# A change to a kernel

A Trainium2 kernel in raw Bass. Each change is traced through the code before it is run; then its result is given, and at the end why.

## The inputs

From the reference program:

~~~python
D_MODEL = 2048
BATCH = 1
SEQ = 128
DEPTH = 1
DEC_BATCH = 1
DEC_SEQ = 512
PAST_LEN = 256
GRID_W = 64
N_HEADS = 16
Q_LORA = 512
KV_LORA = 256
D_NOPE = 128
D_ROPE = 64
D_V = 128
ROPE_FREQS = D_ROPE // 4
ROPE_BASE = 10000.0
Q_BLOCK = 128
GM_WIDTH = 2048
GM_GROUPS = 8
GM_GC = GM_WIDTH // GM_GROUPS
CHUNK = 128
N_EXPERTS = 16
D_FF_EXPERT = D_MODEL // 2
EC_FACTOR = 2
IN_SPLITS = (Q_LORA, KV_LORA, D_ROPE, GM_WIDTH, GM_WIDTH, D_MODEL, D_MODEL)
IN_WIDTH = sum(IN_SPLITS)
EPS = 1e-6
kernel_name = "hybrid_mla_gmlp_ec_diffusion_step"
_drawn_inputs = setup_inputs
def setup_inputs(seed: int = 0) -> dict:
    key = jax.random.key(seed)
    ks = jax.random.split(key, 32)
    f = jnp.float32
    nrm = lambda k, shape, s: jax.random.normal(k, shape, f) * s
    L, D, H = DEPTH, D_MODEL, N_HEADS
    return {
        'x_prompt': nrm(ks[0], (BATCH, SEQ, D), 1.0),
        'x_sample': nrm(ks[1], (DEC_BATCH, DEC_SEQ, D), 1.0),
        'c': nrm(ks[2], (DEC_BATCH, D), 1.0),
        'cache_ckv': nrm(ks[3], (DEC_BATCH, L, PAST_LEN, KV_LORA), 1.0),
        'cache_krope': nrm(ks[4], (DEC_BATCH, L, PAST_LEN, D_ROPE), 1.0),
        'c_ctx': nrm(ks[5], (D,), 1.0),
        'g_attn': 1.0 + nrm(ks[6], (L, D), 0.02),
        'g_ffn': 1.0 + nrm(ks[7], (L, D), 0.02),
        'w_ada': nrm(ks[8], (L, D, 6 * D), 0.5 * D ** -0.5),
        'b_ada': nrm(ks[9], (L, 6 * D), 0.02),
        'w_in': nrm(ks[10], (L, D, IN_WIDTH), D ** -0.5),
        'g_qa': 1.0 + nrm(ks[11], (L, Q_LORA), 0.02),
        'w_qb': nrm(ks[12], (L, Q_LORA, H * (D_NOPE + D_ROPE)), Q_LORA ** -0.5),
        'g_kv': 1.0 + nrm(ks[13], (L, KV_LORA), 0.02),
        'w_uk': nrm(ks[14], (L, KV_LORA, H, D_NOPE), KV_LORA ** -0.5),
        'w_uv': nrm(ks[15], (L, KV_LORA, H, D_V), KV_LORA ** -0.5),
        'w_o_mla': nrm(ks[16], (L, H * D_V, D), (H * D_V) ** -0.5),
        'g_sgu': 1.0 + nrm(ks[17], (L, GM_WIDTH), 0.02),
        'w_s': nrm(ks[18], (L, GM_GROUPS, CHUNK, CHUNK), CHUNK ** -0.5),
        'b_s': 1.0 + nrm(ks[19], (L, GM_GROUPS, CHUNK), 0.02),
        'w_o_gm': nrm(ks[20], (L, GM_WIDTH, D), GM_WIDTH ** -0.5),
        'w_out': nrm(ks[21], (L, D, D), D ** -0.5),
        'w_router': nrm(ks[22], (L, D, N_EXPERTS), D ** -0.5),
        'w_e1': nrm(ks[23], (L, N_EXPERTS, D, D_FF_EXPERT), D ** -0.5),
        'w_e3': nrm(ks[24], (L, N_EXPERTS, D, D_FF_EXPERT), D ** -0.5),
        'w_e2': nrm(ks[25], (L, N_EXPERTS, D_FF_EXPERT, D), D_FF_EXPERT ** -0.5),
        'g_final': 1.0 + nrm(ks[26], (D,), 0.02),
    }
def setup_inputs(seed=0):
    import zlib
    import numpy as np
    out = dict(_drawn_inputs(seed))
    spreads = {}
    factors = {'cache_ckv': 8.0,
     'cache_krope': 8.0,
     'g_attn': 2.893,
     'g_ffn': 8.0,
     'g_qa': 8.0,
     'w_qb': 2.703,
     'g_kv': 2.708,
     'w_uk': 3.105,
     'g_sgu': 8.0,
     'b_s': 8.0,
     'g_final': 2.896}
    for name, (base, spread) in spreads.items():
        noise = np.random.default_rng([zlib.crc32(name.encode()), seed]).standard_normal(out[name].shape)
        drawn = base * np.exp(spread * noise) if base else spread * noise
        out[name] = __import__('jax').numpy.asarray(drawn.astype(out[name].dtype))
    for name, factor in factors.items():
        out[name] = (out[name] * factor).astype(out[name].dtype)
    return out
~~~

## The kernel

This version passes the check below. Parts that the changes do not touch are left out, as marked.

~~~python
from contextlib import ExitStack
import numpy as np
import concourse.bass as bass
from concourse import mybir
ALU = mybir.AluOpType
ACT = mybir.ActivationFunctionType
AX = mybir.AxisListType
F32 = mybir.dt.float32
F32R = mybir.dt.float32r
U32 = mybir.dt.uint32
P = 128
D = 2048
KT = D // P
N_CTX, N_LAT = 128, 512
N_TOK = N_CTX + N_LAT
TT = N_TOK // P
N_PAST = 256
Q_LORA, KV_LORA, D_ROPE = 512, 256, 64
HEADS, D_NOPE, D_V = 16, 128, 128
# ... lines 20 to 27 left out
NC = 512
KG = 4
PIECE = KG * NC
EPS = 1e-6
KEYT = (N_TOK + N_PAST) // P
N_KEY = KEYT * P
LAT_KEYS = N_KEY - N_CTX
SM_SCALE = float(D_NOPE + D_ROPE) ** -0.5
# ... lines 36 to 41 left out
        self.hi, self.split, self.used = sem(f"{name}_hi"), sem(f"{name}_split"), sem(f"{name}_used")
        self.n_stage, self.n_w = n_stage, n_w
class Map:
    def __init__(self, nc, at):
        self.nc, self.at = nc, at
    def new(self, name, shape, dtype):
        size = 4 * int(np.prod(shape[1:]))
        t = self.nc.alloc_sbuf_tensor_at(name, list(shape), dtype, offset=self.at)
        self.at += (size + 31) // 32 * 32
        assert self.at <= SBUF_TO, (name, self.at)
        return t
# ... lines 53 to 55 left out
    def sem(name):
        made.append(nc.alloc_semaphore(name))
        return made[-1]
# ... lines 59 to 65 left out
def piece_hi(act, st, n, slot, uses, dst, src):
    act.wait_ge(st.landed[slot], 16 * uses)
    act.wait_ge(st.used, n + 1)
    act.activation(dst, src, ACT.Copy).then_inc(st.hi, 1)
# ... lines 70 to 72 left out
def product(pe, out, x_hi, x_lo, w_hi, w_lo, first, last):
    pe.matmul(out, x_hi, w_hi, start=first, stop=False)
    pe.matmul(out, x_hi, w_lo, start=False, stop=False)
    return pe.matmul(out, x_lo, w_hi, start=False, stop=last)
# ... lines 77 to 81 left out
def dense_piece(pe, st, n, g, wslot, W, x_hi, x_lo, acc, acc_ready, acc_free, evacuated, width=NC):
# ... lines 83 to 99 left out
def phase_front(nc, M, I, W, O):
    m = Map(nc, M.phase_at)
    hT_at = m.at
    M.hT_hi = m.new("hT_hi", [P, KT, N_TOK], F32R)
    M.hT_lo = m.new("hT_lo", [P, KT, N_TOK], F32R)
    M.hT_end = m.at
# ... lines 106 to 115 left out
    M.qk_at = m.at
# ... lines 117 to 133 left out
    M.qaT_hi, M.qaT_lo = (m.new(f"qaT_{h}", [P, KG, N_TOK], F32R) for h in ("hi", "lo"))
    m.at = kr_at
    M.krT_hi, M.krT_lo = (m.new(f"krT_{h}", [P, N_KEY], F32R) for h in ("hi", "lo"))
# ... lines 137 to 139 left out
    table = m.new("rope_rows_sb", [P, TT, 2 * D_ROPE], F32)
    m = Map(nc, M.hT_end)
    xT = m.new("xT", [P, KT, N_TOK], F32)
    M.wv_at = m.at = kr_at + 2 * 4 * N_KEY
# ... lines 144 to 148 left out
    one = m.new("one_col", [P, 2, 32], F32)
# ... lines 150 to 156 left out
    draw = [Map(nc, at).new(f"w_raw{b}", [P, PIECE], F32) for b, at in enumerate((W.hi_at + 8 * PIECE, W.lo_at + 8 * PIECE))]
    acc = [W.stage[:, 2 + r, :] for r in range(2)]
    part = Map(nc, W.at)
    M.hw_raw = [part.new(f"hw_raw{n}", [P, split_width(n) + (0 if n else 2 * HW_V)], F32) for n in range(2)]
    M.hw_hi, M.hw_lo = (part.new(f"hw_{h}", [P, 2, HW_K + HW_N + HW_R], F32R) for h in ("hi", "lo"))
# ... lines 162 to 168 stand in the diff
    W_CHUNK = {c: c - 2 + 4 if c < GU else c - 6 if c < GA else c - 2 for c in range(2, N_CH)}
    BLOCKS = 4
    ADA2_AT = [n for n in range(2 * KG, KG * N_CH - KG) if n not in (2 * KG + 1, 2 * KG + 3)]
    ADA2_AT = sorted(ADA2_AT + [n for n in range(10 * KG, KG * N_CH) if n % KG == 3 and n != 55][:BLOCKS * KT - len(ADA2_AT)])
    assert len(ADA2_AT) == BLOCKS * KT
    with ExitStack() as ctx:
        sem = phase_semaphores(ctx, nc, M)
# ... lines 176 to 186 left out
        d_in, d_hi, d_split, d_used = [sem("in_landed0"), sem("in_landed1")], sem("in_hi"), sem("in_split"), sem("in_used")
        acc_ready, acc_free = sem("in_acc_ready"), sem("in_acc_free")
        b_landed, b_acc, b_sum, b_row = [sem("ada2_in0"), sem("ada2_in1")], sem("ada2_acc"), sem("ada2_sum"), sem("ada2_row")
        st_sem = [M.pool_sem(f"in_store{t}") for t in range(TT)]
        b_in, mod_out = M.pool_sem("i_b_in"), M.pool_sem("i_mod_out")
        consts, consts2, past_in = M.pool_sem("qk_consts"), M.pool_sem("gm_consts"), M.pool_sem("past_in")
        ctx_out, gv_in, back_in = M.pool_sem("ctx_out"), M.pool_sem("gv_in"), M.pool_sem("qk_back_in")
        q_out, kv_out = [M.pool_sem(f"q_out{b}") for b in range(3)], [M.pool_sem(f"kv_out{b}") for b in range(2)]
        g_out = [M.pool_sem(f"gm_out{t}") for t in range(TT)]
        M.front_stored = [(st_sem[t], 16 * n_stores(N_CH)) for t in range(TT)] + [(mod_out, 64 * BLOCKS)]
        q_sq, q_var, q_std, q_inv, q_hat, q_tr, q_hi, q_lo = (sem(f"q_{n}") for n in ("sq", "var", "std", "inv", "hat", "tr", "hi", "lo"))
        k_sq, k_var, k_std, k_inv, k_hat, k_tr, k_hi, k_lo = (sem(f"k_{n}") for n in ("sq", "var", "std", "inv", "hat", "tr", "hi", "lo"))
        rot_part, rot = sem("k_rot_part"), sem("k_rot")
        g_sq, g_sum, g_var, g_std, g_inv, g_hat, g_mm, g_mix, g_tr, g_ev = (
            sem(f"gm_{n}") for n in ("sq", "sum", "var", "std", "inv", "hat", "mm", "mix", "tr", "ev"))
# ... lines 202 to 212 left out
        def _(sp):
# ... lines 214 to 217 left out
            def load_ada(n):
                if n >= 4:
                    sp.wait_ge(a_used, n - 3)
                sp.dma_start(W.stage[:, n % 4, :], I["w_ada1"][n // A1, n % A1]).then_inc(a_in[n % 4], 16)
            def load_in(n):
                if n >= 2:
                    sp.wait_ge(d_split, n - 1)
# ... lines 225 to 227 left out
            def load_ada2(n):
# ... lines 229 to 232 left out
                sp.dma_start(W.stage[:, n % 2, :], I["w_ada2"][n // KT, n % KT]).then_inc(b_landed[n % 2], 16)
# ... lines 234 to 249 left out
            for n in range(KG, KG * N_CH):
                load_in(n)
                for i, at in enumerate(ADA2_AT):
                    if at == n:
                        load_ada2(i)
# ... lines 255 to 260 stand in the diff
            pool.wait_ge(ident0, 1)
            pool.affine_select(out=M.ident[:], in_=M.ident[:], compare_op=ALU.not_equal, fill=1.0, base=0,
                               pattern=[[-1, P]], channel_multiplier=1).then_inc(ident_ok, 1)
            pool.memset(one[:], 0.0).then_inc(one0, 1)
            pool.wait_ge(one0, 1)
            pool.memset(one[:, 0, 0:1], 1.0).then_inc(one_ok, 1)
            pool.memset(one[:, 1, 1:2], 1.0).then_inc(one_ok, 1)
# ... lines 268 to 304 left out
            pool.wait_ge(rot, 2)
# ... lines 306 to 340 left out
            for c in range(GA, N_CH):
                if c == N_CH - 1:
                    mod_store(3)
                    pool.wait_ge(d_used, KG * c + 2)
                    pool.dma_start(M.ckvT_hi[:], M.kvT_hi_d[:, 0:2, :]).then_inc(M.kv_in, 16)
                    pool.wait_ge(d_used, KG * c + 3)
                    pool.dma_start(M.ckvT_lo[:], M.kvT_lo_d[:, 0:2, :]).then_inc(M.kv_in, 16)
# ... lines 348 to 352 left out
        def _(act):
            def norm(t):
# ... lines 355 to 357 left out
                act.activation(square[:], x_row[t % 3][:], ACT.Square, accum_out=st[:, 0, t:t + 1]).then_inc(x_sq, 1)
                act.wait_ge(x_var, t + 1)
                act.activation(st[:, 2, t:t + 1], st[:, 1, t:t + 1], ACT.Sqrt).then_inc(x_std, 1)
            def turned(t):
                for q in range(2):
                    act.wait_ge(x_tr, 4 * t + q + 1)
                    act.activation(xT[:, 4 * q:4 * q + 4, bass.ts(t, P)], ps[q][:].rearrange("p (j n) -> p j n", j=4),
                                   ACT.Copy).then_inc(ev_act, 1)
            def rows(g):
# ... lines 367 to 369 left out
                act.activation(mod_rows[:], ps[5 + g % 2][:, 0:2 * P], ACT.Copy).then_inc(a_rows, 1)
            def modulated(g):
                for k in range(KG * g, KG * g + KG):
                    act.wait_ge(x_mod, 2 * k + 2)
                    act.activation(M.hT_hi[:, k, :], xT[:, k, :], ACT.Copy).then_inc(h_hi, 1)
            def dense_hi(n):
# ... lines 376 to 378 left out
                act.activation(w_piece(W.hi, n), draw[n % 2][:, 0:KG * WIDTH[n // KG]], ACT.Copy).then_inc(d_hi, 1)
# ... lines 380 to 396 left out
            def q_turned(t):
# ... lines 398 to 400 left out
                act.activation(stg[t % 3][0][:], ps[6 + t % 2][:], ACT.Copy).then_inc(q_hi, 1)
            def k_turned():
                for t in range(KEYT):
# ... lines 404 to 411 left out
                    act.activation(stg[b][0][:, 0:3 * P], ps[6 + b][:, 0:3 * P] if t < TT else past[:, t - TT, :], ACT.Copy).then_inc(k_hi, 1)
            def gm_turned(i):
                for t in range(TT):
# ... lines 415 to 418 left out
                    act.activation(gmT[:, t], ps[6 + n % 2][:].rearrange("p (j n) -> p j n", j=KG), ACT.Copy).then_inc(g_ev, 1)
# ... lines 420 to 426 left out
            act.activation(c_st[:, :, 0:2], csil[:].rearrange("p s t -> p t s"), ACT.Copy).then_inc(c_ok, 1)
# ... lines 428 to 461 left out
            for n in range(2):
                w = slice(0, split_width(n))
                act.wait_ge(M.hw_in[n], 16)
                act.activation(M.hw_hi[:, n, w], M.hw_raw[n][:, w], ACT.Copy).then_inc(hw_h, 1)
            evacuate(N_CH - 1)
        @block.vector
        def _(dve):
# ... lines 469 to 545 left out
            def k_norm():
# ... lines 547 to 553 left out
                dve.tensor_tensor(kr_cos[:], raw, table[:, :, 0:D_ROPE], ALU.mult).then_inc(rot_part, 1)
# ... lines 555 to 559 left out
                for h in range(2):
                    dve.tensor_tensor(kr[:, :, bass.ts(h, D_ROPE)], kr_cos[:], kr_sin[:], ALU.add).then_inc(rot, 1)
# ... lines 562 to 641 left out
        def _(pe):
# ... lines 643 to 669 left out
            def dense(c, g, t):
                n, w = KG * c + g, WIDTH[c]
                if t == 0:
                    pe.wait_ge(d_split, n + 1)
# ... lines 674 to 704 left out
            def k_turn(t):
                pe.wait_ge(k_hat, t + 1)
                pe.wait_ge(rot, 2)
# ... lines 708 to 713 left out
                pe.transpose(ps[6 + t % 2][:, 2 * P:3 * P], kr[:, t, :], M.ident[:]).then_inc(k_tr, 1)
# ... lines 715 to 778 left out
HW_K, HW_V = 2 * D_NOPE, 2 * D_V
HW_N, HW_R = KG * D_NOPE, KG * 2 * D_ROPE
def split_width(n):
    return HW_K + HW_N + (0 if n % 2 else HW_R)
def load_head(sp, M, I, n):
    sp.dma_start(M.hw_raw[n % 2][:], I["w_heads_b" if n % 2 else "w_heads_a"][n // 2]).then_inc(M.hw_in[n % 2], 16)
# ... lines 785 to 796 stand in the diff
    M.x_raw_at = M.phase_at + 4 * (2 * KT + KG) * N_TOK
    M.x_raw = Map(nc, M.x_raw_at).new("xT_raw", [P, 2, KG, N_TOK], F32)
    M.proj_w_in, M.proj_x_in = [M.pool_sem(f"proj_w_in{b}") for b in range(4)], [M.pool_sem(f"proj_x_in{b}") for b in range(2)]
    M.x_hi, M.x_lo = (Map(nc, M.phase_at + 4 * h * KT * N_TOK).new(f"xT_{name}", [P, KT, N_TOK], F32R) for h, name in enumerate(("hi", "lo")))
    M.first_w_lo = Map(nc, M.phase_at + 4 * 2 * KT * N_TOK).new("w_first_lo", [P, PIECE], F32R)
    m = Map(nc, M.phase_at)
    ckvT_hi, ckvT_lo = M.ckvT_hi, M.ckvT_lo
    m.at += 3 * 4 * 2 * N_KEY
    two = lambda name, shape: [[m.new(f"{name}_{h}{b}", shape, F32R) for h in ("hi", "lo")] for b in range(2)]
    qn, kn, v = two("qn", [P, N_TOK]), two("kn", [P, N_KEY]), two("v", [P, KEYT, D_V])
    qr = [m.new(f"qr{b}", [P, N_TOK], F32R) for b in range(2)]
    pT = [[m.new(f"pT_{h}0", [P, LAT_KEYS // P, N_LAT], F32R) for h in ("hi", "lo")]]
    pTc = two("pTc", [P, N_CTX])
# ... lines 810 to 812 left out
    own_map = Map(nc, M.wv_at)
    wv = [own_map.new(f"w_v_{h}", [P, 2, 2 * D_V], F32R) for h in ("hi", "lo")]
    LT = N_LAT // P
    HALF = LAT_KEYS // 2
    with ExitStack() as ctx:
        sem = phase_semaphores(ctx, nc, M)
        pair = [ctx.enter_context(nc.psum_tensor(f"h_ps{b}", [P, 2, NC], F32)) for b in range(4)]
        raw_in = M.hw_in
        w_hi, w_lo = sem("hw_hi_done"), sem("hw_lo_done")
        pq, pr, pk, pv = (sem(f"proj_{n}") for n in ("q", "rope", "k", "v"))
# ... lines 823 to 829 stand in the diff
        clear_finished(nc, M)
        block = ctx.enter_context(nc.Block(no_gpsimd_drain=True))
        def tile(a, u):
            return LT * a + u + 1
# ... lines 834 to 837 left out
        def rope_part(t):
            return t[:, 0, HW_K + HW_N:HW_K + HW_N + HW_R].rearrange("p (j n) -> p j n", j=KG)
        def v_raw():
# ... lines 841 to 857 stand in the diff
        def _(sp):
            def next_head(n):
                sp.wait_ge(w_lo, n - 1)
# ... lines 861 to 875 stand in the diff
                sp.dma_start(M.oaT[bass.ts(a, D_V), :], o_sb[a % 2][:]).then_inc(o_out[a % 2], 16)
        @block.gpsimd
        def _(pool):
# ... lines 879 to 881 left out
        def _(act):
            def weights(n):
                b = n % 2
                act.wait_ge(raw_in[b], 16 * (n // 2 + 1))
                if n >= 2:
                    act.wait_ge(pk, n - 1)
                    act.wait_ge(pr, n)
                act.activation(part_hi[:, b, 0:split_width(n)], raw[b][:, 0:split_width(n)], ACT.Copy).then_inc(w_hi, 1)
            def weights_v(j):
                act.wait_ge(raw_in[0], 16 * (j + 1))
                if j:
                    act.wait_ge(pv, 2 * j)
                act.activation(wv[0][:], v_raw(), ACT.Copy).then_inc(wv_hi, 1)
            def evac_qn(n):
                act.wait_ge(pq, n + 1)
                act.activation(qn[n % 2][0][:].rearrange("p (c n) -> p c n", c=2), pair[0][:, :, 0:N_TOK // 2], ACT.Copy).then_inc(e_hi, 1)
            def evac_qr(n):
                act.wait_ge(rot_sum, 2 * (n // 2) + 2)
                act.activation(qr[n % 2][own(n), :], rot[n // 2 % 2][own(n), :], ACT.Copy).then_inc(e_hi, 1)
            def evac_kn(n):
                act.wait_ge(pk, n + 1)
                act.activation(kn[n % 2][0][:].rearrange("p (c n) -> p c n", c=2), pair[0][:, :, 0:N_KEY // 2], ACT.Copy).then_inc(e_hi, 1)
            def evac_v(n):
                act.wait_ge(pv, n + 1)
                for h in range(2):
                    dst, src = v_halves(n, h)
                    ins = act.activation(dst[0], src, ACT.Copy)
                ins.then_inc(e_hi, 1)
# ... lines 910 to 916 stand in the diff
                act.wait_ge(t_done, tile(a, u))
                if a == 0 and u == 0:
                    for stored, n in M.front_stored:
                        act.wait_ge(stored, n)
# ... lines 921 to 942 stand in the diff
                if a:
                    turn_hi(a - 1, 3)
                exp(a, 0)
                if a + 2 < HEADS:
                    weights(a + 2)
                if a % 2:
                    weights_v(a // 2 + 1)
                evac_qn(a + 1)
                turn_hi(a, 0)
                exp(a, 1)
                turn_hi(a, 1)
                evac_qr(a + 1)
                evac_kn(a + 1)
                exp(a, 2)
                if a:
                    evac_o(a - 1)
                turn_hi(a, 2)
                exp(a, 3)
                if a + 2 < HEADS:
                    evac_v(a + 1)
            turn_hi(LAST - 1, 3)
            exp(LAST, 0)
# ... lines 965 to 983 stand in the diff
            lo = lambda out, src, hi: dve.tensor_tensor(out, src, hi.bitcast(F32), ALU.subtract)
            def weights(n):
                b = n % 2
                dve.wait_ge(w_hi, n + 1)
                w = slice(0, split_width(n))
                lo(part_lo[:, b, w], raw[b][:, w], part_hi[:, b, w]).then_inc(w_lo, 1)
            def weights_v(j):
# ... lines 991 to 997 stand in the diff
                dve.wait_ge(pr, j + 1)
                if j:
                    dve.wait_ge(rot_sum, j)
                H = D_ROPE // 2
                toks = bass.ts(j % 2, N_TOK // 2)
                dst = rot[j // 2 % 2]
                dve.tensor_tensor(dst[:, toks], pair[1][:, j % 2, 0:N_TOK // 2], table[:, 0, toks], ALU.mult).then_inc(rot_part, 1)
                for c in range(4):
                    dve.tensor_tensor(rot_sin[bass.ts(c, H), :], pair[1][bass.ts(c ^ 1, H), j % 2, 0:N_TOK // 2],
                                      table[bass.ts(c ^ 1, H), 1, toks], ALU.mult).then_inc(rot_part, 1)
# ... lines 1008 to 1017 stand in the diff
                dve.wait_ge(e_hi, 4 * n + 4)
                for h in range(2):
                    dst, src = v_halves(n, h)
                    ins = lo(dst[1], src, dst[0])
                ins.then_inc(e_lo, 1)
            def top(a, u):
# ... lines 1024 to 1030 stand in the diff
                dve.tensor_scalar(red[:, 1, both], red[:, 0, both], -SM_SCALE, None, ALU.mult).then_inc(neg_ok, 1)
            def divide(a, u):
                dve.wait_ge(exp_ok, tile(a, u))
                both = slice(0, 2) if u == 0 else cols(u)
                dve.reciprocal(red[:, 3, both], red[:, 2, both]).then_inc(inv_ok, 1)
                dve.wait_ge(inv_ok, tile(a, u))
                if u == 0:
                    dve.tensor_scalar(prob_c[:], prob_c[:], red[:, 3, 1:2], None, ALU.mult)
                dve.tensor_scalar(prob[u % 2][:], prob[u % 2][:], red[:, 3, cols(u)], None, ALU.mult).then_inc(p_ok, 1)
# ... lines 1040 to 1056 stand in the diff
                top(a, 0)
                if a:
                    turn_lo(a - 1, 3)
                divide(a, 0)
                if a + 2 < HEADS:
                    weights(a + 2)
                if a % 2:
                    weights_v(a // 2 + 1)
                evac_qn(a + 1)
# ... lines 1066 to 1086 left out
            turn_lo(LAST, 0)
            top(LAST, 2)
            turn_lo(LAST, 1)
# ... lines 1090 to 1111 stand in the diff
            def proj_rope(j):
                if j >= 2:
                    pe.wait_ge(w_lo, 2 * (j // 2) + 1)
                    pe.wait_ge(e_lo, 4 * (j - 1))
                q_half(pair[1], j % 2, rope_part(part_hi), rope_part(part_lo)).then_inc(pr, 1)
            def q_half(out, half, hi, lo):
                c = bass.ts(half, N_TOK // 2)
                for k in range(KG):
                    ins = product(pe, out[:, half, 0:N_TOK // 2], hi[:, k, :], lo[:, k, :], M.qaT_hi[:, k, c], M.qaT_lo[:, k, c],
                                  k == 0, k == KG - 1)
# ... lines 1122 to 1129 stand in the diff
                        c = slice(half * N_KEY // 2, (half + 1) * N_KEY // 2)
                        ins = product(pe, pair[0][:, half, 0:N_KEY // 2], k_part(part_hi, b)[:, bass.ts(k, P)],
                                      k_part(part_lo, b)[:, bass.ts(k, P)], ckvT_hi[:, k, c], ckvT_lo[:, k, c],
# ... lines 1133 to 1159 stand in the diff
                    product(pe, out, qn[b][0][:, rows], qn[b][1][:, rows], kn[b][0][:, k0:k1], kn[b][1][:, k0:k1], True, False)
                    pe.matmul(out, qr[b][:, rows], M.krT_hi[:, k0:k1], start=False, stop=False)
                    return pe.matmul(out, qr[b][:, rows], M.krT_lo[:, k0:k1], start=False, stop=True)
                rows = bass.ts(u + 1, P)
                out = lat_scores(a, u)
# ... lines 1165 to 1176 stand in the diff
            def mix(a):
                b = a % 2
                pe.wait_ge(e_lo, 4 * a + 8 if a + 1 < HEADS else 4 * a + 4)
                pe.wait_ge(pt_lo, tile(a, 3))
                pe.wait_ge(rot_sum, min(a + 4, HEADS))
                product(pe, pair[1][:, 1, 0:N_CTX], v[(a + 1) % 3][0][:, 0, :], v[(a + 1) % 3][1][:, 0, :], pTc[b][0][:], pTc[b][1][:], True, True)
                for k in range(LAT_KEYS // P):
# ... lines 1184 to 1193 stand in the diff
                scores(a, 0)
                if a:
                    turn(a - 1, 3)
                proj_q(a + 1)
                scores(a, 1)
                turn(a, 0)
                if a + 2 < HEADS:
                    proj_rope(a + 2)
                proj_k(a + 1)
# ... lines 1203 to 1208 left out
                if a + 2 < HEADS:
# ... lines 1210 to 1215 left out
            scores(LAST, 2)
            turn(LAST, 1)
            scores(LAST, 3)
# ... lines 1219 to 1225 stand in the diff
    m.at += 2 * 4 * KT * N_TOK
    side = m.new("side", [P, TT, NC], F32)
    assert m.at == M.x_raw_at
    x_raw = M.x_raw
    m.at += 4 * 2 * KG * N_TOK
    more = m.new("more", [P, TT, NC], F32)
    turned = Map(nc, W.hi_at + 8 * PIECE).new("m_turned", [P, 2, KG, P], F32)
    rows = Map(nc, W.lo_at + 8 * PIECE)
# ... lines 1234 to 1238 left out
    M.shift_logit = m.new("shift_logit", [P, 2, EXPERTS], F32)
    M.squares = m.new("x_squares", [P, D // NC, TT], F32)
    M.logitT = m.new("logitT", [P, N_TOK], F32)
    M.part_sum = m.new("part_sum", [P, EXPERTS], F32)
# ... lines 1243 to 1250 left out
    M.xg = [[wide(first_xg[:, i, t, :]) for t in range(TT)] for i in range(2)]
    M.xg.append([wide(third_xg[:, t, :] if t < 4 else more[:, t, :]) for t in range(TT)])
    M.xg.append([wide(last_xg[:, t, :]) for t in range(TT)])
    N_CH = D // NC
# ... lines 1255 to 1259 left out
    M.ew_landed = [M.pool_sem(f"ew_landed{n}") for n in range(8)]
    with ExitStack() as ctx:
        new = phase_semaphores(ctx, nc, M)
        sem = lambda n: new(f"proj_{n}")
        ps = [ctx.enter_context(nc.psum_tensor(f"p_ps{b}", [P, NC], F32)) for b in range(8)]
        w_in, w_h, w_split, w_used = M.proj_w_in, sem("w_hi"), sem("w_split"), sem("w_used")
        x_in, x_h, x_l = M.proj_x_in, sem("x_hi"), sem("x_lo")
        acc_ready, acc_free = sem("acc_ready"), sem("acc_free")
        side_in = [M.pool_sem(f"proj_side_in{t}") for t in range(TT)]
        gate_in, stored = M.pool_sem("proj_gate_in"), [M.pool_sem(f"proj_stored{t}") for t in range(TT)]
        turn_out = [M.pool_sem(f"proj_turn_out{b}") for b in range(2)]
        res, tr, tr_ev = sem("res"), sem("tr"), sem("tr_ev")
        w_r_in, shift_in, ones_ok = sem("w_router_in"), sem("shift2_in"), sem("ones_ok")
        gain_in, gain_ok, xg_ok, sq_ok = M.pool_sem("proj_gain_in"), sem("gain2_ok"), sem("xg_ok"), sem("sq_ok")
# ... lines 1274 to 1276 left out
        M.xn_stored, M.h2_stored = stored, [M.pool_sem(f"proj_h2_stored{i}") for i in range(D // NC)]
        clear_finished(nc, M)
        block = ctx.enter_context(nc.Block(no_gpsimd_drain=True))
        stage = lambda n: W.stage[:, n % 4, :]
# ... lines 1281 to 1293 left out
        def _(sp):
            def load_w(n):
                sp.wait_ge(w_split, n - 3)
                sp.dma_start(stage(n), WT[n // PER][(n % PER) // KG, n % KG]).then_inc(w_in[n % 4], 16)
            def load_x(s, g):
                if x_at(s, g) >= 2:
                    sp.wait_ge(x_l, x_at(s, g) - 1)
                if s == MLA and g == 0:
                    for b in range(2):
                        sp.wait_ge(M.o_out[b], 16 * (HEADS // 2))
# ... lines 1304 to 1307 left out
                sp.dma_start(x_raw[:, g % 2], src).then_inc(x_in[g % 2], 16)
# ... lines 1309 to 1327 left out
            for q in range(4):
                sp.wait_ge(w_split, N_PIECES - 3 + q)
                sp.dma_start(W.stage[:, q, :], I["w_e1"][0, q]).then_inc(M.ew_landed[q], 16)
        @block.gpsimd
        def _(pool):
# ... lines 1333 to 1354 left out
            for j in range(4):
                pool.tensor_copy(M.part_sum[32 * j:32 * j + EXPERTS, :], M.ident[32 * j:32 * j + EXPERTS, 32 * j:32 * j + EXPERTS]).then_inc(part_ok, 1)
# ... lines 1357 to 1390 left out
        def _(act):
            def weights(n):
# ... lines 1393 to 1395 left out
                else:
                    for b in range(2):
                        act.wait_ge(M.o_out[b], 16 * (HEADS // 2))
                act.activation(W.hi[:, n % 2, :], stage(n), ACT.Copy).then_inc(w_h, 1)
            def x_part(s, g):
                act.wait_ge(x_in[g % 2], 16 * (x_at(s, g) // 2 + 1))
                wait_free_group(act, s, g)
                act.activation(x_hi[:, KG * g:KG * g + KG, :], x_raw[:, g % 2], ACT.Copy).then_inc(x_h, 1)
            def back(i):
                for t in range(TT):
# ... lines 1406 to 1409 left out
                    act.activation(turned[:, n % 2], ps[5 + n % 2][:].rearrange("p (j n) -> p j n", j=KG), ACT.Copy).then_inc(tr_ev, 1)
            def last_hi():
                wait_free_group(act, OUT, KG - 1)
                for t in range(TT):
                    n = TT * (N_CH - 1) + t
                    act.wait_ge(tr, n + 1)
                    act.activation(x_hi[:, KT - KG:KT, bass.ts(t, P)], ps[5 + n % 2][:].rearrange("p (j n) -> p j n", j=KG), ACT.Copy).then_inc(x_h, 1)
            def square(i, t):
# ... lines 1418 to 1422 left out
                act.activation(junk, side[:, t, :], ACT.Square, accum_out=M.squares[:, i, t:t + 1]).then_inc(sq_ok, 1)
            def xg_turned(i, t):
# ... lines 1425 to 1432 left out
                act.activation(dst, wide(src[:]), ACT.Copy).then_inc(xg_ev, 1)
# ... lines 1434 to 1566 left out
        def _(pe):
            def dense(n, t):
# ... lines 1569 to 1576 left out
                for j in range(KG):
                    k = KG * g + j
                    w_lo = W.lo[:, n % 2, :] if n else M.first_w_lo[:]
# ... lines 1580 to 1653 left out
def phase_experts(nc, M, I, W, O):
# ... lines 1655 to 1703 left out
    LAST = EXPERTS - 1
    stage = lambda slot: W.stage[:, slot, :] if slot < 4 else more_stage[slot - 4][:]
    TXG = ((0, 6), (6, 12), (12, 16))
    with ExitStack() as ctx:
        sem = phase_semaphores(ctx, nc, M)
        pair = [ctx.enter_context(nc.psum_tensor(f"e_ps{b}", [P, 2, NC], F32)) for b in range(4)]
# ... lines 1710 to 1712 left out
        x_tr, x_hi, x_lo, sil_ok, hid_ok, h_tr, h_hi, h_lo, y_ev = (
# ... lines 1714 to 1843 left out
        def _(act):
# ... lines 1845 to 1878 left out
            for t in range(TT):
                act.activation(aff[:, t, :], logits[:, t, :], ACT.Exp, bias=sm[:, 1, t:t + 1],
                               accum_out=sm[:, 2, t:t + 1]).then_inc(ex, 1)
# ... lines 1882 to 1902 left out
            def f_squares(t):
                act.wait_ge(f_in[t % N_F], 32 * (t // N_F + 1))
                for h in range(2):
# ... lines 1906 to 1909 left out
                    act.activation(pair[0][:], f_x[t % N_F][h][:].rearrange("p (c n) -> p c n", c=2), ACT.Square,
                                   accum_out=fst[:, h, t:t + 1]).then_inc(f_sq, 1)
# ... lines 1912 to 1914 left out
            def l_square(h):
# ... lines 1916 to 1920 left out
                act.activation(pair[0][0:SLOTS], xg[:, bass.ts(h, D // 2)].rearrange("p (c n) -> p c n", c=2), ACT.Square,
                               accum_out=rst[:, h:h + 1]).then_inc(l_sq, 1)
# ... lines 1923 to 1953 left out
            def lo(n, j, i):
                slot = j % NS
                w = j % NW if i is None else (N0 + j) % NW
                piece_lo(dve, s, n, W.lo[:, w, :], stage(slot), W.hi[:, w, :])
# ... lines 1958 to 2285 left out
def build(nc, I, O, phases=99):
    outer = ExitStack()
    M, W = Names(), Names()
    M.finished = []
    M.pool_sem = lambda name: outer.enter_context(nc.semaphore(name))
    keep = Map(nc, SBUF_FROM)
    M.ident = keep.new("ident", [P, P], F32)
    M.c_st = keep.new("c_st", [P, KT, 32], F32)
    W.at = keep.at
    W.stage = keep.new("w_stage", [P, 4, PIECE], F32)
    W.hi_at = keep.at
    W.hi = keep.new("w_hi", [P, 3, PIECE], F32R)
    W.lo_at = keep.at
    W.lo = keep.new("w_lo", [P, 3, PIECE], F32R)
    M.phase_at = keep.at
    dram = lambda name, shape: nc.dram_tensor(name, shape, F32, kind="Internal").ap()
    M.mod = dram("mod", [2, 6 * D])
    M.acts = dram("acts", [N_TOK, 4 * D])
    M.oaT = dram("oaT", [D, N_TOK])
    M.ma = dram("ma", [N_TOK, D])
    M.mT = dram("mT", [D, N_TOK])
    M.xn = dram("xn", [N_TOK, D])
    M.h2 = dram("h2", [N_TOK, D + 16])
    M.obT = dram("obT", [D, N_TOK])
    rounded = lambda name, shape: nc.dram_tensor(name, shape, F32R, kind="Internal").ap()
    M.qaT_hi_d, M.qaT_lo_d = (rounded(f"qaT_{h}_d", [TT, P, KG * P]) for h in ("hi", "lo"))
    M.kvT_hi_d, M.kvT_lo_d = (rounded(f"kvT_{h}_d", [P, 3, N_KEY]) for h in ("hi", "lo"))
# ... lines 2313 to 2357 left out
def kernel(**inputs):
# ... lines 2359 to 2361 left out
    arrays, I, O = {}, {}, {}
    front = {n: np.asarray(inputs[n]) for n in ("c", "c_ctx", "g_attn", "w_ada", "b_ada")}
    mix = {n: np.asarray(inputs[n]) for n in ("cache_ckv", "cache_krope", "w_s", "b_s")}
# ... lines 2365 to 2374 left out
        I[name] = nc.dram_tensor(f"in_{name}", a.shape, mybir.dt.from_np(a.dtype), kind="ExternalInput").ap()
# ... lines 2376 to 2380 left out
~~~

## The check

Each version is built for the chip and then run in the instruction-level simulator with its race detector on. The run must end, and the outputs must be finite and agree with the reference within bounds. A version can fail by a data race, a semaphore race, a deadlock, NaN or inf, wrong values, a read of memory that it has not written, or a refusal by the build. The simulator fills memory that was never written with NaN and refuses most reads of bytes that still belong to an earlier tile.

## Change 1, to the kernel above

~~~diff
--- before.py
+++ after.py
@@ -162,7 +162,8 @@
     first = Map(nc, M.phase_at)
     M.third_v = [first.new(f"v_{h}2", [P, KEYT, D_V], F32R) for h in ("hi", "lo")]
     M.ckvT_hi, M.ckvT_lo = (first.new(f"ckvT_{h}", [P, 2, N_KEY], F32R) for h in ("hi", "lo"))
-    M.hw_in, M.kv_in = [M.pool_sem("hw_in0"), M.pool_sem("hw_in1")], M.pool_sem("kv_in")
+    M.rope_table = Map(nc, W.hi_at + 8 * PIECE).new("rope_cols_sb", [P, 2, N_TOK], F32)
+    M.hw_in, M.kv_in, M.tab_in = [M.pool_sem("hw_in0"), M.pool_sem("hw_in1")], M.pool_sem("kv_in"), M.pool_sem("tab_in")
     N_CH = 2 + 4 * D // NC
     WIDTH = [Q_LORA, KVR] + [NC] * (N_CH - 2)
     GV, GU, GA = 2, 6, 10
@@ -255,6 +256,8 @@
             sp.wait_ge(b_sum, BLOCKS)
             for n in range(2):
                 load_head(sp, M, I, n)
+            sp.wait_ge(d_split, KG * N_CH - 1)
+            sp.dma_start(M.rope_table[:].rearrange("p a n -> p (a n)"), I["rope_cols"]).then_inc(M.tab_in, 16)
         @block.gpsimd
         def _(pool):
             pool.memset(M.ident[:], 0.0).then_inc(ident0, 1)
@@ -785,12 +788,14 @@
 def phase_heads(nc, M, I, W):
     raw, part_hi, part_lo = M.hw_raw, M.hw_hi, M.hw_lo
     m = Map(nc, W.at + 4 * (split_width(0) + 2 * HW_V + split_width(1)) + 4 * 4 * (HW_K + HW_N + HW_R))
-    table = m.new("rope_cols_sb", [P, 2, N_TOK], F32)
+    rot = [m.new(f"rot{b}", [P, N_TOK], F32) for b in range(2)]
+    rot_sin = m.new("rot_sin", [P, N_TOK // 2], F32)
     prob = [m.new(f"prob{b}", [P, LAT_KEYS], F32) for b in range(2)]
     prob_c = m.new("prob_ctx", [P, N_CTX], F32)
     o_sb = [m.new(f"oT{b}", [P, N_TOK], F32) for b in range(2)]
-    rot = [m.new(f"rot{b}", [P, N_TOK], F32) for b in range(2)]
-    rot_sin = m.new("rot_sin", [P, N_TOK // 2], F32)
+    table = M.rope_table
+    assert m.at <= W.hi_at + 8 * PIECE
+    m.at = W.hi_at + 8 * PIECE + 4 * 2 * N_TOK
     pT1 = [m.new(f"pT_{h}1", [P, LAT_KEYS // P, N_LAT], F32R) for h in ("hi", "lo")]
     red = m.new("softmax_cols", [P, 4, 3], F32)
     assert m.at <= M.phase_at
@@ -823,7 +828,7 @@
         rot_part, rot_sum, e_hi, e_lo = sem("rot_part"), sem("rot_sum"), sem("part_hi"), sem("part_lo")
         s_done, mx_ok, neg_ok, exp_ok, inv_ok, p_ok, t_done, pt_hi, pt_lo, o_done, o_ev = (
             sem(n) for n in ("s_done", "mx_ok", "neg_ok", "exp_ok", "inv_ok", "p_ok", "t_done", "pt_hi", "pt_lo", "o_done", "o_ev"))
-        o_out, tab_in = [M.pool_sem("o_out0"), M.pool_sem("o_out1")], sem("tab_in")
+        o_out, tab_in = [M.pool_sem("o_out0"), M.pool_sem("o_out1")], M.tab_in
         first_x_hi, first_w_hi = sem("first_x_hi"), sem("first_w_hi")
         M.o_out = o_out
         kv_in, wv_hi, wv_lo = M.kv_in, sem("w_v_hi_done"), sem("w_v_lo_done")
@@ -841,17 +846,19 @@
             return raw[0][:, split_width(0):].rearrange("p (k n) -> p k n", k=2)
         def v_tiles(n):
             return range(4, KEYT) if n % 2 else range(4)
+        def v_bank(n):
+            return pair[1] if n else pair[3]
         def v_halves(n, h):
             first = n - n % 2
             ks = v_tiles(n)
-            src = pair[1][:].rearrange("p c (t h d) -> p (c t) h d", h=2, d=D_V)[:, 0:len(ks), h, :]
+            src = v_bank(n)[:].rearrange("p c (t h d) -> p (c t) h d", h=2, d=D_V)[:, 0:len(ks), h, :]
             return [v[(first + h + 1) % 3][part][:, ks.start:ks.stop, :] for part in range(2)], src
         def own(n):
             return slice(D_ROPE * (n % 2), D_ROPE * (n % 2) + D_ROPE)
         def lat_scores(a, u):
-            return pair[(2, 0, 3, 2)[u] if a == HEADS - 1 else 2 + u % 2][:, :, 0:HALF]
-        def ctx_scores():
-            return pair[2][:, 0, HALF:HALF + P]
+            return pair[(0, 2, 3, 0)[u] if a == HEADS - 1 else 2 + u % 2][:, :, 0:HALF]
+        def ctx_scores(a):
+            return pair[0 if a == HEADS - 1 else 2][:, 0, HALF:HALF + P]
         def cols(u):
             return slice(2 * (u % 2), 2 * (u % 2) + 1)
         @block.sync
@@ -861,15 +868,17 @@
                 if n % 2 == 0:
                     sp.wait_ge(wv_lo, n // 2)
                 load_head(sp, M, I, n)
-            sp.dma_start(table[:].rearrange("p a n -> p (a n)"), I["rope_cols"]).then_inc(tab_in, 16)
             next_head(2)
             for a in range(HEADS):
                 if a + 3 < HEADS:
                     next_head(a + 3)
+                if a == HEADS - 3:
+                    sp.wait_ge(pq, HEADS)
+                    sp.wait_ge(pr, HEADS)
+                    sp.dma_start(M.x_raw[:, 0], M.obT.rearrange("(g j p) n -> g p j n", g=KG, j=KG)[0]).then_inc(M.proj_x_in[0], 16)
                 if a == HEADS - 2:
                     sp.wait_ge(pv, HEADS)
                     sp.dma_start(W.stage[:, 0, :], I["w_o_gm"][0, 0]).then_inc(M.proj_w_in[0], 16)
-                    sp.dma_start(M.x_raw[:, 0], M.obT.rearrange("(g j p) n -> g p j n", g=KG, j=KG)[0]).then_inc(M.proj_x_in[0], 16)
                     for n in range(1, KG):
                         sp.dma_start(W.stage[:, n, :], I["w_o_gm"][0, n]).then_inc(M.proj_w_in[n], 16)
                 sp.wait_ge(o_ev, a + 1)
@@ -910,7 +919,7 @@
             def exp(a, u):
                 act.wait_ge(neg_ok, tile(a, u))
                 if u == 0:
-                    act.activation(prob_c[:], ctx_scores(), ACT.Exp, bias=red[:, 1, 1:2], scale=SM_SCALE, accum_out=red[:, 2, 1:2])
+                    act.activation(prob_c[:], ctx_scores(a), ACT.Exp, bias=red[:, 1, 1:2], scale=SM_SCALE, accum_out=red[:, 2, 1:2])
                 act.activation(prob[u % 2][:].rearrange("p (c n) -> p c n", c=2), lat_scores(a, u), ACT.Exp, bias=red[:, 1, cols(u)],
                                scale=SM_SCALE, accum_out=red[:, 2, cols(u)]).then_inc(exp_ok, 1)
             def turn_hi(a, u):
@@ -921,22 +930,26 @@
                 if u == 0:
                     if a >= 2:
                         act.wait_ge(o_done, a - 1)
-                    act.activation(pTc[a % 2][0][:], ctx_scores(), ACT.Copy)
+                    act.activation(pTc[a % 2][0][:], ctx_scores(a), ACT.Copy)
                 act.activation(pT[a % 2][0][:, :, bass.ts(u, P)].rearrange("p (c k) q -> p c k q", c=2),
                                lat_scores(a, u).rearrange("p c (k q) -> p c k q", q=P), ACT.Copy).then_inc(pt_hi, 1)
             def evac_o(a):
                 if a >= 2:
                     act.wait_ge(o_out[a % 2], 16 * (a // 2))
                 act.wait_ge(o_done, a + 1)
-                act.activation(o_sb[a % 2][:, 0:N_CTX], pair[1][:, 1, 0:N_CTX], ACT.Copy)
-                act.activation(o_sb[a % 2][:, N_CTX:], pair[1][:, 0, :], ACT.Copy).then_inc(o_ev, 1)
+                lat = N_LAT if a < HEADS - 1 else N_LAT - P
+                act.activation(o_sb[a % 2][:, N_CTX:N_CTX + lat], pair[1][:, 0, 0:lat], ACT.Copy)
+                if a == HEADS - 1:
+                    act.wait_ge(o_done, a + 2)
+                    act.activation(o_sb[a % 2][:, N_TOK - P:], pair[1][:, 1, N_CTX:N_CTX + P], ACT.Copy)
+                act.activation(o_sb[a % 2][:, 0:N_CTX], pair[1][:, 1, 0:N_CTX], ACT.Copy).then_inc(o_ev, 1)
             def x_hi(k):
                 act.activation(M.x_hi[:, k, :], M.x_raw[:, 0, k, :], ACT.Copy).then_inc(first_x_hi, 1)
             act.sem_inc(w_hi, 2)
             weights_v(0)
+            evac_kn(0)
             evac_qn(0)
             evac_qr(0)
-            evac_kn(0)
             evac_v(0)
             LAST = HEADS - 1
             for a in range(LAST):
@@ -965,19 +978,19 @@
             exp(LAST, 1)
             evac_v(LAST)
             turn_hi(LAST, 0)
-            exp(LAST, 2)
-            turn_hi(LAST, 1)
-            exp(LAST, 3)
             act.wait_ge(M.proj_x_in[0], 16)
             x_hi(0)
             x_hi(1)
+            exp(LAST, 2)
+            turn_hi(LAST, 1)
+            x_hi(2)
+            x_hi(3)
+            exp(LAST, 3)
             evac_o(LAST - 1)
             turn_hi(LAST, 2)
             turn_hi(LAST, 3)
             act.wait_ge(M.proj_w_in[0], 16)
             act.activation(W.hi[:, 0, :], W.stage[:, 0, :], ACT.Copy).then_inc(first_w_hi, 1)
-            x_hi(2)
-            x_hi(3)
             evac_o(LAST)
         @block.vector
         def _(dve):
@@ -991,7 +1004,7 @@
                 dve.wait_ge(wv_hi, j + 1)
                 lo(wv[1][:], v_raw(), wv[0][:]).then_inc(wv_lo, 1)
             def evac_qn(n):
-                dve.wait_ge(e_hi, 4 * n + 1)
+                dve.wait_ge(e_hi, 4 * n + 1 if n else 2)
                 lo(qn[n % 2][1][:].rearrange("p (c n) -> p c n", c=2), pair[0][:, :, 0:N_TOK // 2],
                    qn[n % 2][0][:].rearrange("p (c n) -> p c n", c=2)).then_inc(e_lo, 1)
             def rotate(j):
@@ -1008,10 +1021,10 @@
                 dve.wait_ge(rot_part, 5 * j + 5)
                 dve.tensor_tensor(dst[:, toks], dst[:, toks], rot_sin[:], ALU.add).then_inc(rot_sum, 1)
             def evac_qr(n):
-                dve.wait_ge(e_hi, 4 * n + 2)
+                dve.wait_ge(e_hi, 4 * n + 2 if n else 3)
                 lo(qr[n % 2][own(n + 1), :], rot[n // 2 % 2][own(n), :], qr[n % 2][own(n), :]).then_inc(e_lo, 1)
             def evac_kn(n):
-                dve.wait_ge(e_hi, 4 * n + 3)
+                dve.wait_ge(e_hi, 4 * n + 3 if n else 1)
                 lo(kn[n % 2][1][:].rearrange("p (c n) -> p c n", c=2), pair[0][:, :, 0:N_KEY // 2],
                    kn[n % 2][0][:].rearrange("p (c n) -> p c n", c=2)).then_inc(e_lo, 1)
             def evac_v(n):
@@ -1024,7 +1037,7 @@
                 dve.wait_ge(s_done, tile(a, u))
                 n_mx = (LT + 1) * a + u + 2
                 if u == 0:
-                    dve.tensor_reduce(red[:, 0, 1:2], ctx_scores(), AX.X, ALU.max).then_inc(mx_ok, 1)
+                    dve.tensor_reduce(red[:, 0, 1:2], ctx_scores(a), AX.X, ALU.max).then_inc(mx_ok, 1)
                 dve.tensor_reduce(red[:, 0, cols(u)], lat_scores(a, u), AX.XY, ALU.max).then_inc(mx_ok, 1)
                 dve.wait_ge(mx_ok, n_mx)
                 both = slice(0, 2) if u == 0 else cols(u)
@@ -1040,17 +1053,17 @@
             def turn_lo(a, u):
                 dve.wait_ge(pt_hi, tile(a, u))
                 if u == 0:
-                    lo(pTc[a % 2][1][:], ctx_scores(), pTc[a % 2][0][:])
+                    lo(pTc[a % 2][1][:], ctx_scores(a), pTc[a % 2][0][:])
                 part = lambda h: pT[a % 2][h][:, :, bass.ts(u, P)].rearrange("p (c k) q -> p c k q", c=2)
                 lo(part(1), lat_scores(a, u).rearrange("p c (k q) -> p c k q", q=P), part(0)).then_inc(pt_lo, 1)
             dve.sem_inc(w_lo, 2)
+            weights_v(0)
+            evac_kn(0)
             dve.wait_ge(tab_in, 16)
-            weights_v(0)
-            evac_qn(0)
             rotate(0)
             rotate(1)
+            evac_qn(0)
             evac_qr(0)
-            evac_kn(0)
             evac_v(0)
             LAST = HEADS - 1
             for a in range(LAST):
@@ -1090,22 +1103,24 @@
             divide(LAST, 2)
             top(LAST, 3)
             divide(LAST, 3)
+            def x_lo(k):
+                dve.wait_ge(first_x_hi, k + 1)
+                lo(M.x_lo[:, k, :], M.x_raw[:, 0, k, :], M.x_hi[:, k, :])
+            x_lo(0)
             turn_lo(LAST, 2)
             turn_lo(LAST, 3)
+            x_lo(1)
             dve.wait_ge(o_done, HEADS - 1)
-            for k in range(KG):
-                dve.wait_ge(first_x_hi, k + 1)
-                lo(M.x_lo[:, k, :], M.x_raw[:, 0, k, :], M.x_hi[:, k, :])
-                if k == 1:
-                    dve.wait_ge(first_w_hi, 1)
-                    lo(M.first_w_lo[:], W.stage[:, 0, :], W.hi[:, 0, :])
+            dve.wait_ge(first_w_hi, 1)
+            lo(M.first_w_lo[:], W.stage[:, 0, :], W.hi[:, 0, :])
+            x_lo(2)
+            x_lo(3)
         @block.tensor
         def _(pe):
             def proj_q(n):
                 b = n % 2
                 pe.wait_ge(w_lo, n + 1)
-                if n:
-                    pe.wait_ge(e_lo, 4 * n - 1)
+                pe.wait_ge(e_lo, 4 * n - 1 if n else 1)
                 for half in range(2):
                     ins = q_half(pair[0], half, q_part(part_hi, b), q_part(part_lo, b))
                 ins.then_inc(pq, 1)
@@ -1122,8 +1137,10 @@
                 return ins
             def proj_k(n):
                 b = n % 2
-                pe.wait_ge(e_lo, 4 * n + 1)
-                if n == 0:
+                if n:
+                    pe.wait_ge(e_lo, 4 * n + 1)
+                else:
+                    pe.wait_ge(w_lo, 1)
                     pe.wait_ge(kv_in, 32)
                 for half in range(2):
                     for k in range(2):
@@ -1133,27 +1150,29 @@
                                       k == 0, k == 1)
                 ins.then_inc(pk, 1)
             def proj_v(n):
-                pe.wait_ge(rot_sum, min(n + 2, HEADS))
+                if n:
+                    pe.wait_ge(rot_sum, min(n + 2, HEADS))
                 if n >= 2:
                     pe.wait_ge(o_ev, n - 1)
                 pe.wait_ge(wv_lo, n // 2 + 1)
                 for i, t in enumerate(v_tiles(n)):
                     for k in range(2):
-                        ins = product(pe, pair[1][:, i // 2, bass.ts(i % 2, 2 * D_V)], ckvT_hi[:, k, bass.ts(t, P)], ckvT_lo[:, k, bass.ts(t, P)],
+                        ins = product(pe, v_bank(n)[:, i // 2, bass.ts(i % 2, 2 * D_V)], ckvT_hi[:, k, bass.ts(t, P)], ckvT_lo[:, k, bass.ts(t, P)],
                                       wv[0][:, k, :], wv[1][:, k, :], k == 0, k == 1)
                 ins.then_inc(pv, 1)
             def scores(a, u):
                 b = a % 2
                 if u == 0:
                     pe.wait_ge(e_lo, 4 * a + 3)
-                    if a:
+                    if 0 < a < HEADS - 1:
                         pe.wait_ge(pt_lo, tile(a - 1, 2))
                 elif a == HEADS - 1:
-                    if u > 1:
-                        pe.wait_ge(pt_lo, tile(a - 1, 3) + u - 2)
+                    pe.wait_ge(pt_lo, tile(a - 1, 3) + u - 2)
                 elif u == 1:
                     if a:
                         pe.wait_ge(pt_lo, tile(a - 1, 3))
+                    else:
+                        pe.wait_ge(e_lo, 4)
                 else:
                     pe.wait_ge(pt_lo, tile(a, u - 2))
                 def one(out, rows, k0, k1):
@@ -1165,12 +1184,12 @@
                 for h in range(2):
                     ins = one(out[:, h, :], rows, N_CTX + h * HALF, N_CTX + (h + 1) * HALF)
                 if u == 0:
-                    ins = one(ctx_scores(), slice(0, P), 0, N_CTX)
+                    ins = one(ctx_scores(a), slice(0, P), 0, N_CTX)
                 ins.then_inc(s_done, 1)
             def turn(a, u):
                 pe.wait_ge(p_ok, tile(a, u))
                 if u == 0:
-                    pe.transpose(ctx_scores(), prob_c[:], M.ident[:])
+                    pe.transpose(ctx_scores(a), prob_c[:], M.ident[:])
                 for k in range(LAT_KEYS // P):
                     ins = pe.transpose(lat_scores(a, u)[:, k // 3, bass.ts(k % 3, P)], prob[u % 2][:, bass.ts(k, P)], M.ident[:])
                 ins.then_inc(t_done, 1)
@@ -1184,10 +1203,25 @@
                     ins = product(pe, pair[1][:, 0, :], v[(a + 1) % 3][0][:, k + 1, :], v[(a + 1) % 3][1][:, k + 1, :], pT[b][0][:, k, :], pT[b][1][:, k, :],
                                   k == 0, k == LAT_KEYS // P - 1)
                 ins.then_inc(o_done, 1)
-            proj_q(0)
+            def mix_last():
+                a, b = HEADS - 1, (HEADS - 1) % 2
+                v_hi, v_lo = v[(a + 1) % 3]
+                pe.wait_ge(e_lo, 4 * a + 4)
+                pe.wait_ge(pt_lo, tile(a, 2))
+                pe.wait_ge(o_ev, a)
+                product(pe, pair[1][:, 1, 0:N_CTX], v_hi[:, 0, :], v_lo[:, 0, :], pTc[b][0][:], pTc[b][1][:], True, True)
+                for q in (slice(0, N_LAT - P), slice(N_LAT - P, N_LAT)):
+                    if q.start:
+                        pe.wait_ge(pt_lo, tile(a, 3))
+                    out = pair[1][:, 1, N_CTX:N_CTX + P] if q.start else pair[1][:, 0, q]
+                    for k in range(LAT_KEYS // P):
+                        ins = product(pe, out, v_hi[:, k + 1, :], v_lo[:, k + 1, :], pT[b][0][:, k, q], pT[b][1][:, k, q],
+                                      k == 0, k == LAT_KEYS // P - 1)
+                    ins.then_inc(o_done, 1)
+            proj_k(0)
             proj_rope(0)
             proj_rope(1)
-            proj_k(0)
+            proj_q(0)
             proj_v(0)
             LAST = HEADS - 1
             for a in range(LAST):
@@ -1219,7 +1253,7 @@
             mix(LAST - 1)
             turn(LAST, 2)
             turn(LAST, 3)
-            mix(LAST)
+            mix_last()
 def phase_projects(nc, M, I, W):
     m = Map(nc, M.phase_at)
     x_hi, x_lo = M.x_hi, M.x_lo
~~~

### Trace

1. The hunks, in order.
 - Front: `M.rope_table` (5120 B per partition) at `W.hi_at + 8 * PIECE`, and `tab_in` becomes a pool semaphore.
 - Front SP: waits `d_split` 71, then loads the table.
 - Heads map: `rot`, `rot_sin` move first, table leaves, `pT1` and `red` restart after the table.
 - `v_bank(0)` is pair[3]. Head 15 scores use pairs (0,2,3,0), and `ctx_scores(a)` follows.
 - SP: the `x_raw[:, 0]` load moves to a=13, behind `pq` and `pr` 16.
 - ACT: `evac_o` splits for head 15, `evac_kn(0)` goes first, `x_hi` goes earlier.
 - DVE: head-0 waits 1, 2, 3 are renumbered, `tab_in` waits later, `x_lo` is spread out.
 - PE: the prologue becomes k, rope, rope, q, v; score waits change; `mix_last` raises `o_done` twice.

2. Space, in bytes from `W.at`. The stage is 0..32768, `W.hi` 32768..57344, `W.lo` 57344..81920. raw0 takes 7168, raw1 3072, hw_hi and hw_lo 10240 each, so `m` begins at 30720. `rot` ends at 35840, `rot_sin` 37120, `prob` 43264, `prob_c` 43776, `o_sb` 48896. The first assert needs ≤ 49152 and holds. The table is 49152..54272; `pT1` ends at 78848, `red` at 78912, below 81920. Both asserts hold.

3. Does the table DMA overwrite live bytes in the front? Its bytes are `draw[0]`. N_CH is 18, so pieces run 0..71; piece 70 uses `draw[0]`, piece 71 `draw[1]`. `d_split` 71 means piece 70 is split, after `d_hi`. The slot has no later load. PE does not need SP beyond that wait. Closed.

4. Does moved `rot` meet other tenants? rot0 is 30720..33280, and stage slot 3 (24576..32768) is reloaded at a=14 after `pv` 16. rot0 serves heads 12 and 13 last, since `j // 2 % 2` is 1 for 14 and 15. PE waits `e_lo` 59 for `scores(14, 0)`, earlier than proj_v(15), which covers `evac_qr(13)`. The ACT write of `W.hi[:, 0]` (32768..40960) covers the tail of rot0, rot1, `rot_sin`, prob0 and the head of prob1. It follows `turn_hi(LAST, 3)`, hence every transpose and, through `e_lo` 63, `evac_qr(15)`. `prob_c` now falls in `W.hi` slot 1, written only after the front; the slot is a weight buffer there. Closed.

5. Prologue counts. DVE runs weights_v, kn (`e_lo` 1), rotate 0 and 1, qn (2), qr (3), v (4). ACT runs kn, qn, qr, v, giving `e_hi` 1..4, and the DVE waits are 1, 2, 3, 4. PE `proj_k(0)` waits `w_lo` 1 (met by `sem_inc(w_lo, 2)`) and `kv_in` 32. `proj_q(0)` waits `e_lo` 1, so pair[0] is free. ACT `evac_qr(0)` needs `rot_sum` 2, which DVE gives without needing `evac_qn`. No cycle.

6. Of PE, `weights(2)` waits only `pk` 1 and `pr` 2, while `proj_q(0)` now comes after `proj_k(0)`. Can it overwrite `part_hi` slot 0 under `proj_q(0)`? ACT has already passed `evac_qn(0)`, which waits `pq` 1, before its loop. DVE waits `w_hi` 3 after that. Ordered.

7. Pair[3] for v of head 0: four tiles of 256 columns fill both banks. `scores(0, 1)` writes pair[3] and now waits `e_lo` 4, after both readers. `proj_rope(2)` into pair[1] waits `e_lo` 4, which lies after rotate 0 and 1 on DVE. `proj_v(1)` uses pair[1] behind `rot_sum` 3. Later heads keep qn, qr, kn, v: `proj_q(1)` waits `e_lo` 3, past qn of head 0 (2). Closed.

8. Head 15 scores. u=0 on pair[0]: `e_lo` 63 is past `evac_kn(15)`, pair[0]'s last projection reader. u=1 on pair[2]: `tile(14, 3) - 1` = 59 = tile(14, 2), the last turn on pair[2]. u=2 on pair[3]: 60 = tile(14, 3). u=3 on pair[0]: 61 = tile(15, 0), after `turn_lo` consumed both lat and ctx. The ctx group starts after the lat group of its bank is complete; the Trainium skill's PSUM page says `first_mm` clears bits and not data, so the finished columns survive.

9. `mix_last`. `o_ev` 15 frees pair[1]. `pt_lo` 63 covers columns 0..383 and `pTc`; 64 covers 384..511. `o_done` goes to 16, then 17. ACT reads pair[1] bank 0 (0:384) at 16 while PE writes bank 1 (128:256); PSUM collisions are per bank, so these are apart. ACT touches bank 1 only after `o_done` 17. The ctx columns 0:128 are a finished group, so the later start leaves their data. `o_sb` is covered as 128..512, 512..640, 0..128, and `o_ev` is raised once. DVE's `o_done` 15 still means mix(14). Closed.

10. SP at a=13 waits `pq` 16, reached at PE a=14. Can PE need SP meanwhile? Head 15's weights were issued at a=12. `evac_o(13)` needs `o_out[1]` 96, heads 1..11, already issued; `evac_o(14)` needs 112 from heads 0..12. `proj_q(15)` needs neither head 13's store nor anything later. No deadlock.

11. What does `x_raw[:, 0]` cover, at phase offset 92160..102400? The listed heads tensors end there: 21504 + 10240 + 14336 + 14336 + 5120 + 24576 + 2048 = 92160. `qaT` has its last reads in proj_q and proj_rope, both counted to 16. Only proj_v's operands lose the `pv` wait: `ckvT` is below 21504, and `wv` sits after `krT` (`kr_at + 2 * 4 * N_KEY`). `krT` is read after this load in either version, so it cannot lie in that range, nor below it among live tensors; `wv` is therefore above. obT's store waits are in omitted lines, but both places come after ACT's first-head waits.

12. Early `x_hi` writes 0..10240: third v (0..7168, head 13) and part of `ckvT_hi`. ACT has passed `evac_o(13)` and `evac_v(LAST)`, so mix(13) and proj_v(15) are done. `x_lo(0)` and `x_lo(1)` cover 40960..46080, which is kn of parity 1. `divide(LAST, 3)` means all head 15 scores ended. `x_lo(2)`, `x_lo(3)` (v of slot 0) and `first_w_lo` (pT of parity 0) follow `o_done` 15, and mix(15) uses v[1] and pT[1]. ACT's wait on `proj_x_in` is met independently of exp(15, 2).

13. No fault survives. The riskiest new access is the early `x_lo(0)` onto kn of head 15, closed by `divide(LAST, 3)` waiting `exp_ok`; next is the early x load, closed by `pq` and `pr` 16. The residual doubt is in the omitted map lines. The forecast is a pass.

Verdict before the run: it passes the check (chance of passing: 85 in 100).

### Result

The version passed the check. It also gave the right result on a Trainium2 chip.

## Why change 1 passed

A near version failed with a data race:

~~~text
RaceCondition: Single-core race (core 0)
WRITE(w_stage_51) without proper synchronization with prior op READ(prob0_7551) which is PE instruction #7326, but this WRITE is only synchronized with PE instructions through #7324. The current op is SDMA packets on HWDGE queue of SP (qSPDynamicHW) engines 0,1,2,3,4,5,6,7,8,9,10,11,12,13,14,15 (#209 on engine 0).
Prior Instruction I-12094 :  PE Matmult out=[dt.float32@h_ps0_set:[[1024, 128], [1, 128]]] in=[dt.float32@ident_49_set:[[128, 128], [1, 128]], dt.float32@prob0_7551_set:[[768, 128], [1, 128]]] start_tensor_calc=True stop_tensor_calc=True is_transpose=True tile_size=(128, 128) tile_position=(0, 0) 
[cut]
~~~

From that version to this one:

~~~diff
--- before.py
+++ after.py
@@ -789,7 +789,7 @@
     raw, part_hi, part_lo = M.hw_raw, M.hw_hi, M.hw_lo
     m = Map(nc, W.at + 4 * (split_width(0) + 2 * HW_V + split_width(1)) + 4 * 4 * (HW_K + HW_N + HW_R))
-    prob = [m.new(f"prob{b}", [P, LAT_KEYS], F32) for b in range(2)]
     rot = [m.new(f"rot{b}", [P, N_TOK], F32) for b in range(2)]
     rot_sin = m.new("rot_sin", [P, N_TOK // 2], F32)
+    prob = [m.new(f"prob{b}", [P, LAT_KEYS], F32) for b in range(2)]
     prob_c = m.new("prob_ctx", [P, N_CTX], F32)
     o_sb = [m.new(f"oT{b}", [P, N_TOK], F32) for b in range(2)]
~~~

The tightest place is the 2048 bytes past 30720, where the small heads tensors begin while `W.stage` slot 3 still runs from 24576 to 32768. SP reloads that slot at `a == HEADS - 2`, and the last wait before the load is `sp.wait_ge(pv, HEADS)`. Whatever lies there must be dead once `proj_v(15)` is done.

Here `rot` comes first, so rot0 is 30720..33280. It last serves head 13, because `j // 2 % 2` is 1 for heads 14 and 15. PE passes `pe.wait_ge(e_lo, 4 * a + 3)` at head 14, value 59, before `proj_v(15)`. DVE has then finished `evac_qr(13)`, which itself follows ACT's read. prob0 starts at 37120, clear of the stage.

The near version put `prob` first, so prob0 was 30720..33792. Its message names a write of `w_stage_51` against a PE transpose reading `prob0_7551` into `h_ps0`. Only head 15's scores lie on pair[0], and of those only u=0 uses prob0, so the read is in `turn(LAST, 0)`; prob0 meets the stage only in slot 3, so the write is that slot's load. `pv` orders PE only through #7324, and the read is #7326. The rule, from the message, is that a completion wait covers only the instructions up to the one awaited.

In the kernel before the change, `table` occupied 30720..35840; `proj_v` waiting `rot_sum` 16 protected it.

The trace in hindsight. The forecast was right. Step 4 decided it: it placed rot0 against stage slot 3, named head 13 as its last user and used `e_lo` 59 to order its reads before `pv` 16. Recounted, one sentence is too narrow: step 11 says that only `proj_v`'s operands lose the `pv` wait, but `proj_k(15)` and the scores, turns and mix that PE issues between `proj_q(15)` and `proj_v(15)` also come after `proj_q(15)` and are not covered by `pq` and `pr` 16. The operands of `proj_k(15)` are `ckvT`, below 21504, and weights in the stage area; the scores, turns and mix read heads tensors that end by 92160, tensors ahead of `M.phase_at`, and `krT`, which step 11 places outside the range, so the conclusion stands. The other counts hold. Step 13 ranks the early `x_lo(0)` as riskiest, while the near run shows the slot-3 overlap to be the tight place. Step 11 rested on left-out lines: it infers where `krT` and `wv` lie from the passing kernel, and obT's store waits are not printed. The simulator pass shows no race there in that run, and the chip run was correct; neither prints the addresses.

To carry over. When a change reorders tensors in a map that overlaps a buffer reloaded early by DMA, recompute which tensor lies under the reload, and check that its last reader precedes the instruction whose semaphore the DMA awaits.
